# A change to a kernel

A Trainium2 kernel in raw Bass. Each change is traced through the code before it is run; then its result is given, and at the end why.

## The inputs

From the reference program:

~~~python
D_MODEL = 1024
BATCH = 1
SEQ = 2048
DEPTH = 1
CHUNK = 64
ROPE_THETA = 10000.0
EPS = 1e-6
NEG_INF = -1e30
ATT_HEAD_DIM = 64
ATT_WIDTH = D_MODEL // 2
ATT_HEADS = ATT_WIDTH // ATT_HEAD_DIM
ATT_KV_HEADS = ATT_HEADS // 4
ATT_GROUP = ATT_HEADS // ATT_KV_HEADS
KV_WIDTH = ATT_KV_HEADS * ATT_HEAD_DIM
WINDOW = 128
WINDOW_CHUNKS = WINDOW // CHUNK
WIN_KEYS = WINDOW_CHUNKS * CHUNK
HGRN_WIDTH = D_MODEL - ATT_WIDTH
HGRN_EXPAND = 128
HGRN_HEADS = HGRN_WIDTH // HGRN_EXPAND
HGRN_HEAD_K = HGRN_EXPAND
HGRN_HEAD_V = HGRN_WIDTH // HGRN_HEADS
D_MIX = ATT_WIDTH + HGRN_WIDTH
_IN_SIZES = (ATT_WIDTH, KV_WIDTH, KV_WIDTH, ATT_WIDTH,
             HGRN_WIDTH, HGRN_WIDTH, HGRN_WIDTH, HGRN_WIDTH)
P_IN = int(sum(_IN_SIZES))
SPLIT_POINTS = tuple(int(v) for v in np.cumsum(_IN_SIZES)[:-1])
kernel_name = "hybrid_swa_sink_hgrn2_block"
_drawn_inputs = setup_inputs
def setup_inputs(seed: int = 0) -> dict:
    key = jax.random.key(seed)
    ks = jax.random.split(key, 8)
    x = jax.random.normal(ks[0], (BATCH, SEQ, D_MODEL), jnp.float32)
    w_norm_pre = 1.0 + 0.01 * jax.random.normal(ks[1], (DEPTH, D_MODEL), jnp.float32)
    w_in = jax.random.normal(ks[2], (DEPTH, D_MODEL, P_IN), jnp.float32) * D_MODEL ** -0.5
    attn_sinks = 0.5 * jax.random.normal(ks[3], (DEPTH, ATT_HEADS), jnp.float32)
    hgrn_lb = 0.1 * jax.random.normal(ks[4], (DEPTH + 1, HGRN_WIDTH), jnp.float32)
    hgrn_norm = 1.0 + 0.01 * jax.random.normal(ks[5], (DEPTH, HGRN_HEAD_V), jnp.float32)
    w_out = jax.random.normal(ks[6], (DEPTH, D_MIX, D_MODEL), jnp.float32) * D_MIX ** -0.5
    w_norm_post = 1.0 + 0.01 * jax.random.normal(ks[7], (DEPTH, D_MODEL), jnp.float32)
    return {"x": x, "w_norm_pre": w_norm_pre, "w_in": w_in, "attn_sinks": attn_sinks,
            "hgrn_lb": hgrn_lb, "hgrn_norm": hgrn_norm, "w_out": w_out,
            "w_norm_post": w_norm_post}
def setup_inputs(seed=0):
    import zlib
    import numpy as np
    out = dict(_drawn_inputs(seed))
    spreads = {}
    factors = {'w_norm_pre': 3.397, 'attn_sinks': 64.0, 'hgrn_norm': 37.797, 'w_norm_post': 46.243}
    for name, (base, spread) in spreads.items():
        noise = np.random.default_rng([zlib.crc32(name.encode()), seed]).standard_normal(out[name].shape)
        drawn = base * np.exp(spread * noise) if base else spread * noise
        out[name] = __import__('jax').numpy.asarray(drawn.astype(out[name].dtype))
    for name, factor in factors.items():
        out[name] = (out[name] * factor).astype(out[name].dtype)
    return out
~~~

## The kernel

This version passes the check below. Parts that the changes do not touch are left out, as marked.

~~~python
import math
from contextlib import ExitStack
import numpy as np
import concourse.bass as bass
from concourse import mybir
FP32 = mybir.dt.float32
FP32R = mybir.dt.float32r
INT32 = mybir.dt.int32
ALU = mybir.AluOpType
ACT = mybir.ActivationFunctionType
AX = mybir.AxisListType
P = 128
SEQ, D_MODEL = 2048, 1024
N = 512
TILES = SEQ // N
KT = D_MODEL // P
CHUNK = 64
CHUNKS = N // CHUNK
PAIRS = N // P
HEADS = 4
QT = 4
# ... lines 22 to 43 left out
def query(h):
    return H0 + 4 * h + 1
# ... lines 46 to 54 left out
Y_POOL = (0, 2)
class Count:
    def __init__(self, sem, per_tile):
        self.sem, self.per_tile = sem, per_tile
    def start(self, engine):
        engine.sem_inc(self.sem, self.per_tile)
    def after(self, tile, i):
        assert -self.per_tile <= i < self.per_tile
        return tile * self.per_tile + (self.per_tile + i + 1)
def hybrid_block(nc, x, x_rows, weights, cos, sin, vectors, w_post, squares, out):
    ctx = ExitStack()
    with ctx:
        def sb(name, shape, dt=FP32):
            return ctx.enter_context(nc.sbuf_tensor(name, [P] + shape, dt))
        def sem(name):
            return ctx.enter_context(nc.semaphore(name))
        x_in = sb("x_in", [KT, N])
        h_hi, h_lo = sb("h_hi", [KT, N], FP32R), sb("h_lo", [KT, N], FP32R)
        mix_hi, mix_lo = sb("mix_hi", [KT, N], FP32R), sb("mix_lo", [KT, N], FP32R)
        w_raw = sb("w_raw", [RAW_SLOTS, KT, P])
        w_hi, w_lo = (sb(n, [max(SPLIT_SLOT) + 1, KT, P], FP32R) for n in ("w_hi", "w_lo"))
        q_gate = sb("q_gate", [2 * QT, N])
        queries = q_gate[:, 0:QT, :].rearrange("p q n -> p (q n)").rearrange(
            "p (h c j n) -> p h c j n", h=2, c=CHUNKS, j=2)
        k_t = sb("k_t", [2, CHUNK + N])
        v_t = sb("v_t", [CHUNK + N])
# ... lines 81 to 97 stand in the diff
        sq_in = sb("sq_in", [2, P])
        ident = sq_in[:, 0, :]
        causal = sq_in[:, 1, :].bitcast(INT32)
        first_mask = sb("first_mask", [P])
        w_post_t = sb("w_post_t", [2, N])
        vec = sb("vec", [KT + 1 + 2 * HEADS + 4])
        w_pre, w_head = vec[:, 0:KT], vec[:, KT:KT + 1]
        lb_in, sink_in = vec[:, KT + 1:KT + 1 + 2 * HEADS], vec[:, KT + 1 + 2 * HEADS:]
        lb, lb_rest = sb("lb", [HEADS]), sb("lb_rest", [HEADS])
        lb_e = sb("lb_e", [2 * HEADS])
# ... lines 108 to 114 stand in the diff
        y_sq, y_bias, y_scale = sb("y_sq", [8]), sb("y_bias", [4]), sb("y_scale", [4])
        eps = sb("eps", [1])
        bank = [ctx.enter_context(nc.psum_tensor(f"bank{i}", [P, N], FP32)) for i in range(8)]
        score_b, probs_b, att_b, tok_b, pair_b = bank[3:]
        def acc(w):
            return bank[w % 3]
        y_bank = (score_b, bank[2], bank[0], bank[1]), (probs_b, att_b, tok_b, pair_b)
        x_first = [sem(f"x_first{k}") for k in range(0, KT, 2)]
# ... lines 123 to 129 stand in the diff
        tile_done = count("tile_done", WT - 2)
        x_summed, y_done = count("x_summed", 1), count("y_done", 8)
        scored, turned, weighed = (count(n, CHUNKS) for n in ("scored", "turned", "weighed"))
        G = HEADS * PAIRS
        to_tok, a_u, o_done, o_turned = (count(n, G) for n in ("to_tok", "a_u", "o_done", "o_turned"))
        hi_split = count("hi_split", WT)
        gate_ln, gate_sig = (count(n, QT + HEADS) for n in ("gate_ln", "gate_sig"))
        f_ln, f_sig, f_log, f_exp, f_end = (count(n, HEADS) for n in ("f_ln", "f_sig", "f_log", "f_exp", "f_end"))
        p_exp, p_turned = count("p_exp", CHUNKS), count("p_turned", CHUNKS)
        kv_ready, o_normed = count("kv_ready", G), count("o_normed", G)
        mixa_hi, mixh_hi = count("mixa_hi", QT), count("mixh_hi", HEADS)
        x_squared, h_hi_done = count("x_squared", KT), count("h_hi_done", KT)
        y_squared, x_rstd, y_rstd = count("y_squared", 8), count("x_rstd", 1), count("y_rstd", 4)
        act_step = count("act_step", 2 * (QT + HEADS) + 2 * HEADS + 3 * HEADS * PAIRS + 1 + 4)
        tile_read = count("tile_read", OUT0)
# ... lines 145 to 171 stand in the diff
        @block.sync
        def _(sp):
            def load_x(tile, row):
                sp.wait_ge(h_lo_done.sem, h_lo_done.after(tile, -1))
                sp.wait_ge(finished.sem, finished.after(tile - 1, -1))
                sp.wait_ge(finished_pool.sem, finished_pool.after(tile - 1, -1))
                sp.dma_start(x_in[:, :, :], x[bass.ts(row, P), :].rearrange("p (k n) -> p k n", k=KT)).then_inc(x_loaded, 16)
            def load_weights(tile, w):
                sp.wait_ge(lo_split.sem, lo_split.after(tile, before(w, RAW_SLOT)))
                sp.dma_start(w_raw[:, RAW_SLOT[w], :, :],
                             weights[w * P:(w + 1) * P, :].rearrange("p (k m) -> p k m", k=KT)).then_inc(w_loaded[RAW_SLOT[w]], 16)
            def load_residual(t, half):
                k = half * KT // 2
                sp.wait_ge(h_lo_done.sem, h_lo_done.after(t + 1, k + KT // 2 - 1))
                sp.dma_start(x_in[:, k:k + KT // 2, :].rearrange("p (b h) n -> p b (h n)", h=2),
                             x_rows[bass.ds(t * N + half * 2 * P, 2 * P), :].rearrange("(b p) f -> p b f", p=P)).then_inc(res_loaded, 16)
            for k in range(0, KT, 2):
                sp.dma_start(x_in[:, k:k + 2, :], x[0:P, k * N:(k + 2) * N].rearrange("p (k n) -> p k n", n=N)).then_inc(x_first[k // 2], 16)
            with sp.Fori(0, TILES) as t:
                for w in range(WT):
                    load_weights(t, w)
                    if w == 0:
                        sp.wait_ge(roped.sem, roped.after(t, -1))
                        sp.dma_start(cos_t[:, :], cos[bass.ts(t, P), :]).then_inc(tables_loaded, 16)
                        sp.dma_start(sin_t[:, :], sin[bass.ts(t, P), :]).then_inc(tables_loaded, 16)
                    if w == H0:
                        load_x(t + 1, (t + 1) % TILES)
                    if w == WT - 3:
                        load_residual(t, 0)
                    if w == WT - 1:
                        load_residual(t, 1)
            for w in range(FIRST_SPLIT):
# ... lines 204 to 211 stand in the diff
                c.start(pe)
            def sum_x(tile):
                pe.wait_ge(x_added.sem, x_added.after(tile, KT - 2))
                pe.matmul(probs_b[:, :], ones[:, :], x_acc[:, :], start=True, stop=True).then_inc(x_summed.sem, 1)
            def products(w, m, last):
                k, part = m // 3, m % 3
                s = SPLIT_SLOT[w]
                stationary, moving = ((w_hi, h_hi), (w_lo, h_hi), (w_hi, h_lo))[part]
                mm = pe.matmul(acc(w)[:, :], stationary[:, s, k, :], moving[:, k, :],
                               start=(m == 0), stop=(m == 3 * KT - 1), skip_group_check=True)
# ... lines 222 to 232 left out
            def scores(t, c):
                if c == 0:
                    pe.wait_ge(roped.sem, roped.after(t, QT))
                    pe.wait_ge(y_read.sem, y_read.after(t, -1))
# ... lines 237 to 243 left out
            def turn(t, c):
                pe.wait_ge(gated.sem, gated.after(t, c - 1))
                pe.transpose(att_b[:, 2 * P:3 * P], v_t[:, chunk(c, 2)], ident)
                pe.wait_ge(p_normed.sem, p_normed.after(t, c))
# ... lines 248 to 255 left out
                mm.then_inc(weighed.sem, 1)
            def pair_to_tok(t, g):
                h, p = divmod(g, PAIRS)
# ... lines 259 to 265 stand in the diff
                if p == 0:
# ... lines 267 to 291 stand in the diff
                g = w - PAIR0
                c = w - SCORES0
                if m == 0 and 1 <= g <= G:
                    pair_out(t, g - 1)
                if m == 4:
                    if 0 <= c < CHUNKS:
                        scores(t, c)
                    if 1 <= c <= CHUNKS:
# ... lines 300 to 309 left out
                if m == 16 and 0 <= g < G:
                    pair_products(t, g)
            pe.wait_ge(dve_setup, 1)
            for k in range(0, KT, 2):
                pe.wait_ge(sq_added, k // 2 + 1)
                mm = pe.matmul(probs_b[:, :], ones[:, :], q_gate[:, k, :], start=(k == 0), stop=(k == KT - 2))
# ... lines 316 to 322 stand in the diff
                    if w < 3:
                        pe.wait_ge(y_read.sem, y_read.after(t, (2, 3, 1)[w] - 8))
                    else:
                        pe.wait_ge(tile_read.sem, tile_read.after(t, w - 3))
                    for m in range(3 * KT):
                        if w == 0 and m % 3 == 0:
                            pe.wait_ge(h_lo_done.sem, h_lo_done.after(t, m // 3))
                        between(t, w, m)
                        products(w, m, m == 3 * KT - 1)
                pe.wait_ge(mixa_lo.sem, mixa_lo.after(t, QT - 1))
                order = [(2 * w + i, b) for w in range(3) for b in range(4) for i in range(2)] + [(KT - 2, b) for b in range(4)]
                step = 3 * (KT - 1)
                for i, (k, b) in enumerate(order):
                    for part in range(3):
                        between(t, OUT0 + (3 * i + part) // step, (3 * i + part) % step)
                        if part == 0 and i % 8 == 0:
                            pe.wait_ge(lo_split.sem, lo_split.after(t, OUT0 + i // 8))
                        if part == 0 and k == 0 and b:
                            pe.wait_ge(tile_read.sem, tile_read.after(t, OUT0 - 4 + b))
                        if part == 0 and i % 8 == 0 and k == KT - 2:
                            pe.wait_ge(mixh_lo.sem, mixh_lo.after(t, HEADS - 2))
# ... lines 344 to 346 left out
                pe.wait_ge(mixh_lo.sem, mixh_lo.after(t, HEADS - 1))
# ... lines 348 to 350 left out
                for w in range(4):
                    pe.wait_ge(lo_split.sem, lo_split.after(t, OUT0 + 4 + w))
# ... lines 353 to 360 left out
        @block.scalar
        def _(act):
            for c in (hi_split, gate_ln, gate_sig, f_ln, f_sig, f_log, f_exp, f_end, p_exp, p_turned, kv_ready,
# ... lines 364 to 370 stand in the diff
            def then(tile, instruction):
                instruction.then_inc(act_step.sem, 1)
                act.wait_ge(act_step.sem, act_step.after(tile, links[0]))
                links[0] += 1
            def split_hi(tile, w):
# ... lines 376 to 382 left out
                act.activation(w_hi[:, SPLIT_SLOT[w], :, :], w_raw[:, RAW_SLOT[w], :, :], ACT.Copy).then_inc(hi_split.sem, 1)
# ... lines 384 to 387 left out
            def gate_first(t, w, i):
                act.wait_ge(tile_done.sem, tile_done.after(t, w))
                if i == QT:
                    act.wait_ge(tile_read.sem, tile_read.after(t, Z0 + QT - 1))
                elif i:
                    act.wait_ge(tile_read.sem, tile_read.after(t, Z0 + i - 1 if i < QT else gate(i - QT - 1)))
                log1p_exp(t, acc(w)[:, :], g_a[:, :]).then_inc(gate_ln.sem, 1)
            def gate_second(t, i):
                act.wait_ge(gate_arg.sem, gate_arg.after(t, i))
# ... lines 397 to 404 left out
            def square_x(tile, k):
                if k == 0:
                    act.wait_ge(x_loaded, tile * 16)
                else:
                    act.wait_ge(x_added.sem, x_added.after(tile, k - 2))
                dst = x_acc if k == 0 else x_sq
                act.activation(dst[:, :], x_in[:, k, :], ACT.Square).then_inc(x_squared.sem, 1)
            def round_h(tile, k):
                act.wait_ge(h_scaled.sem, h_scaled.after(tile, k))
                act.activation(h_hi[:, k, :], x_in[:, k, :], ACT.Copy).then_inc(h_hi_done.sem, 1)
            def square_y(t, half, b):
# ... lines 416 to 418 left out
                act.activation(f_c[:, :], y_bank[half][b][:, :], ACT.Square, accum_out=y_sq[:, i:i + 1]).then_inc(y_squared.sem, 1)
            for k in range(KT):
                if k % 2 == 0:
                    act.wait_ge(x_first[k // 2], 16)
                act.activation(q_gate[:, k, :], x_in[:, k, :], ACT.Square).then_inc(x_squared.sem, 1)
            for h in range(2):
                act.dma_start(w_post_t[:, h, :], w_post[:, h * N:(h + 1) * N]).then_inc(stored[0], 16)
# ... lines 426 to 428 left out
            act.wait_ge(x_summed.sem, x_summed.after(0, 0))
            act.activation(x_acc[:, :], probs_b[:, :], ACT.Ln, scale=1.0 / D_MODEL, bias=eps[:, :]).then_inc(act_setup, 1)
            act.wait_ge(act_setup, 2)
# ... lines 432 to 438 stand in the diff
                    g, c = s - PAIR0, s - SCORES0
                    h, kind = divmod(s - 1 - H0, 4) if H0 < s <= OUT0 else (0, None)
                    z = s - 1 - Z0 if 0 <= s - 1 - Z0 < QT else None
                    if 1 <= g <= G:
                        o = tok_b[:, 2 * P:3 * P]
                        act.wait_ge(o_done.sem, o_done.after(t, g - 1))
# ... lines 445 to 447 left out
                        act.activation(o_tok[:, :], o, ACT.Copy, scale=o_sq[:, :]).then_inc(o_normed.sem, 1)
                    for k in H_PARTS.get(s, ()):
                        round_h(t + 1, k)
                    if s - 1 in ROPE_TILES:
                        r = ROPE_TILES.index(s - 1)
                        src, dst = ((f_a, f_b), (f_c, f_d))[r % 2]
                        act.wait_ge(tile_read.sem, tile_read.after(t, s - 1))
# ... lines 455 to 459 left out
                    if kind == 0:
                        act.wait_ge(tile_done.sem, tile_done.after(t, forget(h)))
                        act.wait_ge(k_dec_done.sem, k_dec_done.after(t, h - 1))
                        act.wait_ge(roped.sem, roped.after(t, QT))
                        log1p_exp(t, acc(forget(h))[:, :], f_a[:, :]).then_inc(f_ln.sem, 1)
                    if kind == 1:
                        act.wait_ge(f_scan.sem, f_scan.after(t, h))
                        act.activation(f_d[:, :], f_c[:, :], ACT.Exp)
                        act.activation(f_b[:, :], f_c[:, :], ACT.Exp, scale=-1.0).then_inc(f_exp.sem, 1)
                    if kind == 3:
                        gate_first(t, gate(h), QT + h)
                    if 1 <= c <= CHUNKS:
                        act.wait_ge(turned.sem, turned.after(t, c - 1))
                        act.activation(v_tok[:, :], att_b[:, 2 * P:3 * P], ACT.Copy)
# ... lines 474 to 482 stand in the diff
                        gate_second(t, z)
                    if kind == 0:
                        act.wait_ge(tile_read.sem, tile_read.after(t, forget(h)))
                        act.activation(f_a[:, :], f_a[:, :], ACT.Exp).then_inc(f_sig.sem, 1)
                    if kind == 3:
                        gate_second(t, QT + h)
                    if 1 <= g <= G and g % PAIRS == 0:
                        head = g // PAIRS - 1
                        act.wait_ge(head_mixed.sem, head_mixed.after(t, head))
                        act.activation(mix_hi[:, QT + head, :], h_mix[:, :], ACT.Copy).then_inc(mixh_hi.sem, 1)
# ... lines 493 to 496 left out
                    if kind == 0:
                        act.wait_ge(f_gate.sem, f_gate.after(t, h))
                        act.activation(f_b[:, :], f_b[:, :], ACT.Ln).then_inc(f_log.sem, 1)
                    if kind == 1:
                        act.wait_ge(f_rel.sem, f_rel.after(t, h))
                        act.activation(decay[:, h % 2, :], g_last[:, :], ACT.Exp)
                        act.activation(f_c[:, :], f_c[:, :], ACT.Exp).then_inc(f_end.sem, 1)
                    j = s - (SCORES0 + CHUNKS + 1)
                    if 0 <= j < QT:
                        act.wait_ge(gated.sem, gated.after(t, CHUNKS - 1))
                        act.activation(mix_hi[:, j, :], q_gate[:, QT + j, :], ACT.Copy).then_inc(mixa_hi.sem, 1)
# ... lines 508 to 514 left out
                            square_y(t, 0, b)
                for b in range(4):
                    square_y(t, 1, b)
                    if b == 0:
# ... lines 519 to 534 stand in the diff
            def then(tile, instruction):
                instruction.then_inc(dve_step.sem, 1)
                dve.wait_ge(dve_step.sem, dve_step.after(tile, links[0]))
                links[0] += 1
            def scale_h(tile, k):
                if k == 0:
# ... lines 541 to 556 stand in the diff
            dve.memset(first_mask[:, CHUNK:P], 0.0)
# ... lines 558 to 565 stand in the diff
            dve.tensor_tensor(lb_e[:, HEADS:], lb_in[:, HEADS:], lb_m[:, :], ALU.subtract).then_inc(dve_setup, 1)
            dve.wait_ge(act_setup, 1)
            dve.tensor_tensor(lb_m[:, :], lb_e[:, 0:HEADS], lb_e[:, HEADS:], ALU.add).then_inc(lb_step, 1)
            dve.wait_ge(lb_step, 2)
            dve.reciprocal(lb_m[:, :], lb_m[:, :]).then_inc(lb_step, 1)
            dve.wait_ge(lb_step, 3)
            dve.tensor_tensor(lb[:, :], lb_e[:, 0:HEADS], lb_m[:, :], ALU.mult).then_inc(lb_step, 1)
            dve.wait_ge(lb_step, 4)
            dve.tensor_scalar(lb_rest[:, :], lb[:, :], -1.0, 1.0, ALU.mult, ALU.add)
# ... lines 575 to 587 stand in the diff
                w = ROPE_TILES[r]
                src = (f_a, f_c)[r % 2]
                dve.wait_ge(tile_done.sem, tile_done.after(t, w))
                dve.wait_ge(k_dec_done.sem, k_dec_done.after(t, -1))
                dve.wait_ge(roped.sem, roped.after(t, r - 2))
                dve.tensor_copy(src[:, :], acc(w)[:, :]).then_inc(tile_read.sem, 1)
            def rope_turn(t, r):
                a, b = ((f_a, f_b), (f_c, f_d))[r % 2]
# ... lines 596 to 600 left out
                if r == 0:
                    for g in range(2):
                        rows = slice(64 * g, 64 * g + 64)
                        last = dve.tensor_tensor(k_t[rows, g, CHUNK:], a[rows, :], b[rows, :], ALU.add)
                else:
                    dve.wait_ge(stored[0], t * 32 + 32)
                    last = dve.tensor_tensor(queries[:, (r - 1) // 2, :, (r - 1) % 2, :], per_chunk(a[:, :]),
                                             per_chunk(b[:, :]), ALU.add)
                last.then_inc(roped.sem, 1)
            def gate_first(t, w, i):
                dve.wait_ge(gate_ln.sem, gate_ln.after(t, i))
                dve.scalar_tensor_tensor(g_a[:, :], acc(w)[:, :], 0.0, g_a[:, :], ALU.min, ALU.subtract).then_inc(gate_arg.sem, 1)
            def gate_second(t, w, i, dst):
                dve.wait_ge(gate_sig.sem, gate_sig.after(t, i))
                dve.tensor_tensor(dst, acc(w)[:, :], g_a[:, :], ALU.mult).then_inc(tile_read.sem, 1)
            def softmax_first(t, c):
# ... lines 617 to 625 left out
                dve.tensor_tensor(pr, src, s_max[:, :].unsqueeze(2).broadcast_to([P, 4, P]), ALU.subtract).then_inc(m_sub.sem, 1)
                if c == 0:
                    dve.memset(first_mask[:, 0:CHUNK], 0.0)
            def softmax_sums(t, c):
                dve.wait_ge(p_exp.sem, p_exp.after(t, c))
                dve.wait_ge(p_normed.sem, p_normed.after(t, c - 1))
# ... lines 632 to 634 left out
            def mix_pair(t, g):
                h, p = divmod(g, PAIRS)
                dve.wait_ge(o_turned.sem, o_turned.after(t, g))
                if p == 0:
                    dve.wait_ge(mixh_lo.sem, mixh_lo.after(t, h - 1))
                dve.tensor_scalar(h_mix[:, pair(p)], pair_b[:, 3 * P:4 * P], w_head, None, ALU.mult).then_inc(mixed.sem, 1)
                if p == PAIRS - 1:
                    dve.wait_ge(mixed.sem, mixed.after(t, g))
                    dve.tensor_tensor(h_mix[:, :], h_mix[:, :], z_r[:, :], ALU.mult).then_inc(head_mixed.sem, 1)
            def copy_y(t, half, b):
                dve.wait_ge(y_squared.sem, y_squared.after(t, 4 * half + b))
                dve.tensor_tensor(q_gate[:, 2 * b + half, :], y_bank[half][b][:, :], w_post_t[:, half, :], ALU.mult).then_inc(y_read.sem, 1)
            with dve.Fori(0, TILES) as t:
                for s in range(WT):
                    g, c = s - PAIR0, s - SCORES0
                    h_of, kind = divmod(s - 1 - H0, 4) if H0 < s <= OUT0 else (0, None)
                    if s - 1 in ROPE_TILES:
                        rope_copy(t, ROPE_TILES.index(s - 1))
                    if s - 1 == V_TILE:
                        dve.wait_ge(tile_done.sem, tile_done.after(t, V_TILE))
                        dve.tensor_copy(v_t[:, CHUNK:], acc(V_TILE)[:, :]).then_inc(tile_read.sem, 1)
# ... lines 656 to 662 stand in the diff
                        scale_h(t + 1, k)
                    if 1 <= g <= G and c >= CHUNKS:
                        mix_pair(t, g - 1)
                    if g == G:
                        dve.wait_ge(mixh_hi.sem, mixh_hi.after(t, HEADS - 1))
                        dve.tensor_tensor(mix_lo[:, KT - 1, :], h_mix[:, :], mix_hi[:, KT - 1, :], ALU.subtract).then_inc(mixh_lo.sem, 1)
                    for k in H_PARTS.get(s, ()):
                        low_h(t + 1, k)
# ... lines 671 to 676 left out
                    if kind == 0:
                        dve.wait_ge(f_ln.sem, f_ln.after(t, h_of))
                        dve.scalar_tensor_tensor(f_a[:, :], acc(forget(h_of))[:, :], 0.0, f_a[:, :], ALU.min,
                                                 ALU.subtract).then_inc(tile_read.sem, 1)
                    if kind == 1:
                        dve.wait_ge(f_exp.sem, f_exp.after(t, h_of))
                        then(t, dve.tensor_copy(g_last[:, :], per_chunk(f_c[:, :])[:, :, CHUNK - 1]))
                        dve.tensor_tensor(per_chunk(f_c[:, :]), g_last[:, :].unsqueeze(2).broadcast_to([P, CHUNKS, CHUNK]),
                                          per_chunk(f_c[:, :]), ALU.subtract).then_inc(f_rel.sem, 1)
                    if kind == 3:
                        gate_first(t, gate(h_of), QT + h_of)
                    if 0 < c < CHUNKS:
                        softmax_first(t, c)
                    if 1 <= g <= G and c < CHUNKS:
                        mix_pair(t, g - 1)
# ... lines 692 to 698 stand in the diff
                        then(t, dve.tensor_scalar(f_b[:, :], f_a[:, :], lb_rest[:, h_of:h_of + 1], lb[:, h_of:h_of + 1],
                                                  ALU.mult, ALU.add))
                        dve.tensor_scalar(f_a[:, :], f_b[:, :], -1.0, 1.0, ALU.mult, ALU.add).then_inc(f_gate.sem, 1)
                    if kind == 3:
# ... lines 703 to 718 stand in the diff
                        gates = q_gate[:, QT:, chunk(c - 1)]
                        dve.wait_ge(weighed.sem, weighed.after(t, c - 1))
                        if c == 1:
                            dve.wait_ge(tile_read.sem, tile_read.after(t, Z0 + QT - 1))
                        dve.tensor_tensor(gates, att_b[:, 0:2 * P].rearrange("p (j n) -> p j n", j=QT), gates,
                                          ALU.mult).then_inc(gated.sem, 1)
                        if c == CHUNKS:
                            dve.tensor_copy(k_t[:, :, 0:CHUNK], k_t[:, :, N:])
                            dve.tensor_copy(v_t[:, 0:CHUNK], v_t[:, N:])
                    if kind == 0:
                        dve.wait_ge(f_log.sem, f_log.after(t, h_of))
                        dve.tensor_tensor_scan(f_c[:, :], reset[:, :], f_b[:, :], 0.0, ALU.mult, ALU.add).then_inc(f_scan.sem, 1)
                    if s == OUT0 + 4:
                        for b in range(4):
                            copy_y(t, 0, b)
                        dve.tensor_scalar(y_bias[:, :], y_sq[:, 0:4], 1.0 / D_MODEL, EPS, ALU.mult, ALU.add).then_inc(y_biased.sem, 1)
                for b in range(4):
                    copy_y(t, 1, b)
                    if b == 0:
                        dve.wait_ge(res_loaded, t * 32 + 32)
                    dve.wait_ge(y_rstd.sem, y_rstd.after(t, b))
# ... lines 740 to 751 stand in the diff
            def split_lo(tile, w):
                pool.wait_ge(hi_split.sem, hi_split.after(tile, w))
                s = SPLIT_SLOT[w]
                pool.tensor_tensor(w_lo[:, s, :, :], w_raw[:, RAW_SLOT[w], :, :], w_hi[:, s, :, :], ALU.subtract).then_inc(lo_split.sem, 1)
            def norm_probs(t, c):
                pr = probs[:, c % 2, :, :]
                pool.wait_ge(p_inv.sem, p_inv.after(t, c))
                pool.tensor_tensor(pr, pr, s_inv[:, :].unsqueeze(2).broadcast_to([P, 4, P]), ALU.mult).then_inc(p_normed.sem, 1)
            def add_x(tile, k):
# ... lines 761 to 769 stand in the diff
                    g, c = s - PAIR0, s - SCORES0
                    h_of, kind = divmod(s - 1 - H0, 4) if H0 < s <= OUT0 else (0, None)
                    if kind == 2:
                        pool.wait_ge(f_exp.sem, f_exp.after(t, h_of))
                        pool.wait_ge(a_u.sem, a_u.after(t, PAIRS * h_of - 1))
                        pool.tensor_tensor(k_dec[:, :], f_a[:, :], f_b[:, :], ALU.mult).then_inc(k_dec_done.sem, 1)
                    j = s - 1 - (SCORES0 + CHUNKS + 1)
                    if 0 <= j < QT:
                        pool.wait_ge(mixa_hi.sem, mixa_hi.after(t, j))
                        pool.tensor_tensor(mix_lo[:, j, :], q_gate[:, QT + j, :], mix_hi[:, j, :], ALU.subtract).then_inc(mixa_lo.sem, 1)
                    if 0 < s - 1 - XSQ0 < KT:
                        add_x(t + 1, s - 1 - XSQ0)
                    if 1 <= g < G and g % PAIRS == 0:
                        h = g // PAIRS - 1
                        pool.wait_ge(mixh_hi.sem, mixh_hi.after(t, h))
                        pool.tensor_tensor(mix_lo[:, QT + h, :], h_mix[:, :], mix_hi[:, QT + h, :],
                                           ALU.subtract).then_inc(mixh_lo.sem, 1)
                    if c == 0:
                        norm_probs(t, c)
                    for w in split_at(s):
                        split_lo(t + w // WT, w % WT)
                    if 0 < c < CHUNKS:
# ... lines 792 to 799 stand in the diff
                    y = q_gate[:, 2 * b, :]
                    pool.wait_ge(y_rstd.sem, y_rstd.after(t, b))
                    pool.tensor_tensor(y, y, y_scale[:, b:b + 1].broadcast_to([P, N]), ALU.mult).then_inc(y_scaled.sem, 1)
                    pool.wait_ge(y_scaled.sem, y_scaled.after(t, b // 2))
                    pool.tensor_tensor(y, y, x_in[:, 2 * b, :], ALU.add).then_inc(finished_pool.sem, 1)
def weight_tiles(w_in, w_out):
    head = lambda start, j: slice(start + 64 * j, start + 64 * j + 64)
    starts = np.cumsum([0, 512, 128, 128, 512, 512, 512, 512])
# ... lines 808 to 817 left out
def rope_tables():
    half = 32
# ... lines 820 to 825 left out
def kernel(x, w_norm_pre, w_in, attn_sinks, hgrn_lb, hgrn_norm, w_out, w_norm_post):
    import concourse.bacc as bacc
    from concourse.bass_utils import run_bass_kernel_spmd
    x = np.asarray(x)
    by_tile = x[0].reshape(TILES, N, KT, P).transpose(0, 3, 2, 1).reshape(TILES * P, KT * N)
    cos, sin = rope_tables()
    by_partition = lambda v: np.asarray(v).reshape(-1, P).T
    sinks = np.repeat(np.asarray(attn_sinks)[0].reshape(2, 2, 2).transpose(2, 0, 1).reshape(2, 4), CHUNK, axis=0)
# ... lines 834 to 840 stand in the diff
        "w_post": np.broadcast_to(np.asarray(w_norm_post), (P, D_MODEL)), "squares": squares,
    }
    arrays = {f"in_{name}": np.ascontiguousarray(a) for name, a in arrays.items()}
# ... lines 844 to 849 left out
~~~

## The check

Each version is built for the chip and then run in the instruction-level simulator with its race detector on. The run must end, and the outputs must be finite and agree with the reference within bounds. A version can fail by a data race, a semaphore race, a deadlock, NaN or inf, wrong values, a read of memory that it has not written, or a refusal by the build. The simulator fills memory that was never written with NaN and refuses most reads of bytes that still belong to an earlier tile.

## Change 1, to the kernel above

~~~diff
--- before.py
+++ after.py
@@ -81,17 +81,18 @@
         cos_t, sin_t = sb("cos_t", [N]), sb("sin_t", [N])
         f_a, f_b, f_c, f_d = (sb(f"f_{c}", [N]) for c in "abcd")
         g_a = sb("g_a", [N])
-        q_dec, k_dec, k_end = sb("q_dec", [N]), sb("k_dec", [N]), sb("k_end", [N])
+        q_dec = sb("q_dec", [PAIRS, 3, CHUNK])
+        k_end = sb("k_end", [PAIRS, 3, CHUNK])
+        k_dec = sb("k_dec", [N])
         v_r, z_r, h_mix = sb("v_r", [N]), sb("z_r", [N]), sb("h_mix", [N])
         probs = sb("probs", [2, 4, P])
         probs_t = sb("probs_t", [N])
         v_tok = sb("v_tok", [P])
-        k_tok = sb("k_tok", [2, P])
-        v_rtok = sb("v_rtok", [P])
+        kv_tok = sb("kv_tok", [2, P])
         a_t = sb("a_t", [P])
         o_tok = sb("o_tok", [P])
         carry = sb("carry", [HEADS, P])
-        ring = sb("ring", [4, P])
+        ring = sb("ring", [2, P])
         x_sq, x_acc = sb("x_sq", [N]), sb("x_acc", [N])
         reset = sb("reset", [N])
         ones = sb("ones", [P])
@@ -108,7 +109,7 @@
         lb_m = sb("lb_m", [HEADS])
         sink8 = sb("sink8", [4])
         g_last = sb("g_last", [CHUNKS])
-        decay = sb("decay", [2, CHUNKS])
+        decay, pair_decay = sb("decay", [2, CHUNKS]), sb("pair_decay", [2, PAIRS])
         top, s_max, s_sum, s_inv = (sb(n, [4]) for n in ("top", "s_max", "s_sum", "s_inv"))
         sink_d = sb("sink_d", [4])
         o_sq = sb("o_sq", [1])
@@ -123,7 +124,7 @@
         x_loaded, tables_loaded = sem("x_loaded"), sem("tables_loaded")
         w_loaded = [sem(f"w_loaded{i}") for i in range(RAW_SLOTS)]
         swapped = [sem(f"swapped{i}") for i in range(2)]
-        res_loaded, vec_loaded = sem("res_loaded"), sem("vec_loaded")
+        res_loaded = sem("res_loaded")
         stored = [sem(f"stored{i}") for i in range(2)]
         def count(name, per_tile):
             return Count(sem(name), per_tile)
@@ -145,27 +146,36 @@
         roped = count("roped", len(ROPE_TILES))
         gate_arg = count("gate_arg", QT + HEADS)
         f_gate, f_scan, f_rel = (count(n, HEADS) for n in ("f_gate", "f_scan", "f_rel"))
-        a_masked, state_b, state_c, mixed = (count(n, G) for n in ("a_masked", "state_b", "state_c", "mixed"))
+        a_masked, state_done, mixed = (count(n, G) for n in ("a_masked", "state_done", "mixed"))
         head_mixed = count("head_mixed", HEADS)
         m_sub, p_inv, gated = (count(n, CHUNKS) for n in ("m_sub", "p_inv", "gated"))
         h_scaled, h_lo_done = count("h_scaled", KT), count("h_lo_done", KT)
-        y_read, y_biased, finished = count("y_read", 8), count("y_biased", 1), count("finished", 4)
+        y_read, y_biased, finished = count("y_read", 8), count("y_biased", 1), count("finished", 8 - len(Y_POOL))
         dve_step = count("dve_step", len(ROPE_TILES) + CHUNKS * 4 + 1 + HEADS * 2)
         dve_setup, lb_step = sem("dve_setup"), sem("lb_step")
         act_setup = sem("act_setup")
         lo_split = count("lo_split", WT)
-        k_dec_done, k_end_done = count("k_dec_done", HEADS), count("k_end_done", HEADS)
+        k_dec_done, k_chunk_end, k_end_done = (count(n, HEADS) for n in ("k_dec_done", "k_chunk_end", "k_end_done"))
         p_normed = count("p_normed", CHUNKS)
         mixa_lo, mixh_lo = count("mixa_lo", QT), count("mixh_lo", HEADS)
         x_added = count("x_added", KT - 1)
         y_scaled, finished_pool = count("y_scaled", 2), count("finished_pool", 2)
-        first_low, sq_added = sem("first_low"), sem("sq_added")
+        sq_added = sem("sq_added")
         def loaded(sems, uses, tile, i, n=1):
             return (sems, tile * (16 * n * uses) + 16 * n * (i + 1))
         def wait_weights(engine, tile, w):
             engine.wait_ge(*loaded(w_loaded[RAW_SLOT[w]], RAW_USES[RAW_SLOT[w]], tile, w // RAW_SLOTS))
         def chunk(c, n=1):
             return slice(c * CHUNK, (c + n) * CHUNK)
+        def by_pair(ap):
+            return ap.rearrange("p (q c n) -> p q c n", q=PAIRS, c=2)
+        def decays(h, i):
+            d = decay[:, h % 2, :].rearrange("p (q c) -> p q c", c=2)[:, :, i]
+            return d.unsqueeze(2).broadcast_to([P, PAIRS, CHUNK])
+        def states(g):
+            h, p = divmod(g, PAIRS)
+            return (carry[:, h, :] if p == 0 else ring[:, (p - 1) % 2, :],
+                    carry[:, h, :] if p == PAIRS - 1 else ring[:, p % 2, :])
         def pair(p):
             return slice(p * P, (p + 1) * P)
         block = ctx.enter_context(nc.Block())
@@ -204,8 +214,8 @@
                 load_weights(TILES, w)
             for w in range(FIRST_SPLIT):
                 wait_weights(sp, TILES, w)
-            for s in stored:
-                sp.wait_ge(s, 32 * (TILES + 1))
+            sp.wait_ge(stored[0], 32 * (TILES + 1))
+            sp.wait_ge(stored[1], 48 * (TILES + 1))
         @block.tensor
         def _(pe):
             for c in (tile_done, x_summed, y_done, scored, turned, weighed, to_tok, a_u, o_done, o_turned):
@@ -259,7 +269,7 @@
                 if p == 0:
                     pe.wait_ge(k_end_done.sem, k_end_done.after(t, h))
                     pe.wait_ge(tile_read.sem, tile_read.after(t, value(h)))
-                pe.transpose(tok_b[:, 0:P], k_end[:, pair(p)], ident)
+                pe.transpose(tok_b[:, 0:P], k_end[:, p, 1:3, :].rearrange("p c n -> p (c n)"), ident)
                 pe.transpose(tok_b[:, P:2 * P], v_r[:, pair(p)], ident).then_inc(to_tok.sem, 1)
             def pair_products(t, g):
                 h, p = divmod(g, PAIRS)
@@ -267,25 +277,18 @@
                     pe.wait_ge(k_dec_done.sem, k_dec_done.after(t, h))
                 pe.wait_ge(mixed.sem, mixed.after(t, g - 1))
                 pe.wait_ge(kv_ready.sem, kv_ready.after(t, g))
-                pe.matmul(pair_b[:, 0:P], k_dec[:, pair(p)], q_dec[:, pair(p)], start=True, stop=True)
-                pe.matmul(pair_b[:, P:2 * P], k_tok[:, 0, :], v_rtok[:, :], start=True, stop=True)
-                pe.matmul(pair_b[:, 2 * P:3 * P], k_tok[:, 1, :], v_rtok[:, :], start=True, stop=True).then_inc(a_u.sem, 1)
-            def states(g):
-                h, p = divmod(g, PAIRS)
-                a = carry[:, h, :] if p == 0 else ring[:, (2 * p + 3) % 4, :]
-                c = carry[:, h, :] if p == PAIRS - 1 else ring[:, (2 * p + 1) % 4, :]
-                return a, ring[:, (2 * p) % 4, :], c
+                pe.matmul(pair_b[:, 0:P].rearrange("p (c n) -> p c n", c=2), k_dec[:, pair(p)], q_dec[:, p, 0::2, :],
+                          start=True, stop=True)
+                pe.matmul(pair_b[0:CHUNK, CHUNK:P], k_end[:, p, 0, :], q_dec[:, p, 2, :], start=True, stop=True)
+                pe.matmul(pair_b[:, P:2 * P], kv_tok[:, 0, :], kv_tok[:, 1, :], start=True, stop=True).then_inc(a_u.sem, 1)
             def pair_out(t, g):
-                h, p = divmod(g, PAIRS)
-                state_a, state_m, _ = states(g)
                 o = tok_b[:, 2 * P:3 * P]
                 pe.wait_ge(a_masked.sem, a_masked.after(t, g))
-                pe.matmul(o, a_t[:, :], v_rtok[:, :], start=True, stop=False, skip_group_check=True)
-                pe.matmul(o[0:64, :], q_dec[:, chunk(2 * p)], state_a, start=False, stop=False, skip_group_check=True)
-                pe.matmul(o[64:128, :], q_dec[:, chunk(2 * p + 1)], state_m, start=False, stop=True,
-                          skip_group_check=True).then_inc(o_done.sem, 1)
+                pe.matmul(o, a_t[:, :], kv_tok[:, 1, :], start=True, stop=False, skip_group_check=True)
+                pe.matmul(o, q_dec[:, g % PAIRS, 0:2, :].rearrange("p c n -> p (c n)"), states(g)[0],
+                          start=False, stop=True, skip_group_check=True).then_inc(o_done.sem, 1)
             def pair_turn(t, g):
-                pe.wait_ge(state_c.sem, state_c.after(t, g))
+                pe.wait_ge(state_done.sem, state_done.after(t, g))
                 pe.wait_ge(o_normed.sem, o_normed.after(t, g))
                 pe.transpose(pair_b[:, 3 * P:4 * P], o_tok[:, :], ident).then_inc(o_turned.sem, 1)
             def between(t, w, m):
@@ -316,7 +319,7 @@
             mm.then_inc(x_summed.sem, 1)
             for i in range(5):
                 pe.matmul(tok_b[:, :], ones[:, :], reset[:, :], start=True, stop=True)
-            pe.wait_ge(stored[1], 32)
+            pe.wait_ge(stored[1], 48)
             with pe.Fori(0, TILES) as t:
                 for w in range(OUT0):
                     pe.wait_ge(lo_split.sem, lo_split.after(t, w))
@@ -364,7 +367,7 @@
                       o_normed, mixa_hi, mixh_hi, x_squared, h_hi_done, y_squared, x_rstd, y_rstd, act_step):
                 c.start(act)
             act.preload_act_table_set("natural_log_exp_and_others")
-            act.dma_start(vec[:, :], vectors).then_inc(vec_loaded, 16)
+            act.dma_start(vec[:, :], vectors).then_inc(stored[1], 16)
             for i in range(2):
                 act.dma_start(sq_in[:, i, :], squares[:, i * P:(i + 1) * P]).then_inc(stored[1], 16)
             links = [0]
@@ -432,7 +435,7 @@
             act.activation(x_acc[:, :], x_acc[:, :], ACT.Exp, scale=-0.5).then_inc(x_rstd.sem, 1)
             for k in range(KT):
                 round_h(0, k)
-                if k == 3:
+                if k == 5:
                     split_hi(0, 1)
             with act.Fori(0, TILES) as t:
                 for s in range(WT):
@@ -474,9 +477,7 @@
                         act.activation(probs_t[:, :], probs_b[:, :], ACT.Copy).then_inc(p_turned.sem, 1)
                     if 0 <= g < G:
                         act.wait_ge(to_tok.sem, to_tok.after(t, g))
-                        act.activation(v_rtok[:, :], tok_b[:, P:2 * P], ACT.Copy)
-                        act.activation(k_tok[0:64, 0, :], tok_b[0:64, 0:P], ACT.Copy)
-                        act.activation(k_tok[64:128, 1, :], tok_b[64:128, 0:P], ACT.Copy).then_inc(kv_ready.sem, 1)
+                        act.activation(kv_tok[:, :, :], tok_b[:, 0:2 * P], ACT.Copy).then_inc(kv_ready.sem, 1)
                     if c == 0:
                         exp_scores(t, c)
                     if z is not None:
@@ -519,16 +520,17 @@
                         act.wait_ge(y_biased.sem, y_biased.after(t, 0))
                     act.wait_ge(y_squared.sem, y_squared.after(t, 4 + b))
                     rstd(t, y_sq[:, 4 + b:5 + b], y_scale[:, b:b + 1], D_MODEL, y_bias[:, b:b + 1]).then_inc(y_rstd.sem, 1)
-                for b in range(4):
-                    act.wait_ge(finished.sem, finished.after(t, b))
+                for b, cols in ((0, (0, 1)), (1, (0, 1)), (2, (0, 1)), (3, (0,)), (3, (1,))):
+                    pieces = sum(2 - (i in Y_POOL) for i in range(b)) + cols[-1] + 1 - (b in Y_POOL)
+                    act.wait_ge(finished.sem, finished.after(t, pieces - 1))
                     if b in Y_POOL:
                         act.wait_ge(finished_pool.sem, finished_pool.after(t, b // 2))
-                    act.dma_start(out[bass.ds(t * N + b * P, P), :].rearrange("p (h n) -> p h n", h=2),
-                                  q_gate[:, 2 * b:2 * b + 2, :]).then_inc(stored[b // 2], 16)
+                    act.dma_start(out[bass.ds(t * N + b * P, P), cols[0] * N:(cols[-1] + 1) * N].rearrange("p (h n) -> p h n", n=N),
+                                  q_gate[:, 2 * b + cols[0]:2 * b + cols[-1] + 1, :]).then_inc(stored[b // 2], 16)
             assert links[0] == act_step.per_tile, links[0]
         @block.vector
         def _(dve):
-            for c in (tile_read, roped, gate_arg, f_gate, f_scan, f_rel, a_masked, state_b, state_c, mixed,
+            for c in (tile_read, roped, gate_arg, f_gate, f_scan, f_rel, a_masked, state_done, mixed,
                       head_mixed, m_sub, p_inv, gated, h_scaled, h_lo_done, y_read, y_biased, finished, dve_step):
                 c.start(dve)
             links = [0]
@@ -541,16 +543,15 @@
                     dve.wait_ge(x_rstd.sem, x_rstd.after(tile, 0))
                 dve.scalar_tensor_tensor(x_in[:, k, :], x_in[:, k, :], w_pre[:, k:k + 1], x_acc[:, :],
                                          ALU.mult, ALU.mult).then_inc(h_scaled.sem, 1)
-            def low_h(tile, k, parts=1):
+            def low_h(tile, k):
                 dve.wait_ge(h_hi_done.sem, h_hi_done.after(tile, k))
-                dve.tensor_tensor(h_lo[:, k, :], x_in[:, k, :], h_hi[:, k, :], ALU.subtract).then_inc(h_lo_done.sem, parts)
+                dve.tensor_tensor(h_lo[:, k, :], x_in[:, k, :], h_hi[:, k, :], ALU.subtract).then_inc(h_lo_done.sem, 1)
             dve.memset(ones[:, :], 1.0)
             dve.memset(reset[:, :].rearrange("p (c n) -> p c n", n=CHUNK)[:, :, 1:CHUNK], 1.0)
             dve.memset(reset[:, :].rearrange("p (c n) -> p c n", n=CHUNK)[:, :, 0:1], 0.0).then_inc(dve_setup, 1)
             dve.memset(eps[:, :], EPS)
             dve.memset(carry[:, :, :], 0.0)
             dve.memset(k_t[:, :, :], 0.0)
-            dve.memset(k_tok[:, :, :], 0.0)
             dve.memset(v_t[:, 0:CHUNK], 0.0)
             dve.memset(a_t[:, :], 0.0)
             dve.memset(first_mask[:, 0:CHUNK], NEG_INF)
@@ -558,8 +559,7 @@
             for k in range(0, KT, 2):
                 dve.wait_ge(x_squared.sem, x_squared.after(0, k + 1))
                 dve.tensor_tensor(q_gate[:, k, :], q_gate[:, k, :], q_gate[:, k + 1, :], ALU.add).then_inc(sq_added, 1)
-            dve.wait_ge(vec_loaded, 16)
-            dve.wait_ge(stored[1], 32)
+            dve.wait_ge(stored[1], 48)
             dve.tensor_tensor(lb_m[:, :], lb_in[:, 0:HEADS], lb_in[:, HEADS:], ALU.max).then_inc(lb_step, 1)
             dve.wait_ge(lb_step, 1)
             dve.tensor_tensor(lb_e[:, 0:HEADS], lb_in[:, 0:HEADS], lb_m[:, :], ALU.subtract)
@@ -575,13 +575,13 @@
             dve.tensor_scalar(sink8[:, :], sink_in, 1.0 / SCALE, None, ALU.mult)
             dve.wait_ge(hi_split.sem, hi_split.after(0, 0))
             dve.tensor_tensor(w_lo[:, 0, :, :], w_raw[:, 0, :, :], w_hi[:, 0, :, :], ALU.subtract).then_inc(lo_split.sem, 1)
-            for k in range(0, KT + 2, 2):
-                if k < KT:
-                    scale_h(0, k)
-                    scale_h(0, k + 1)
+            for k in range(0, KT, 2):
+                scale_h(0, k)
+                scale_h(0, k + 1)
                 if k:
-                    dve.wait_ge(first_low, k // 2)
-                    low_h(0, k - 1, 2)
+                    dve.wait_ge(h_lo_done.sem, h_lo_done.after(0, k - 1))
+                low_h(0, k)
+            low_h(0, KT - 1)
             def per_chunk(ap):
                 return ap.rearrange("p (c n) -> p c n", n=CHUNK)
             def rope_copy(t, r):
@@ -656,7 +656,13 @@
                     if kind == 2:
                         dve.wait_ge(tile_done.sem, tile_done.after(t, query(h_of)))
                         dve.wait_ge(o_done.sem, o_done.after(t, PAIRS * h_of - 1))
-                        dve.tensor_tensor(q_dec[:, :], acc(query(h_of))[:, :], f_d[:, :], ALU.mult).then_inc(tile_read.sem, 1)
+                        dve.tensor_tensor(q_dec[:, :, 0::2, :], by_pair(acc(query(h_of))[:, :]), by_pair(f_d[:, :]),
+                                          ALU.mult).then_inc(tile_read.sem, 1)
+                        dve.wait_ge(f_end.sem, f_end.after(t, h_of))
+                        d = decay[:, h_of % 2, :].rearrange("p (q c) -> p q c", c=2)
+                        dve.tensor_tensor(pair_decay[:, h_of % 2, :], d[:, :, 0], d[:, :, 1], ALU.mult)
+                        dve.wait_ge(tile_read.sem, tile_read.after(t, query(h_of)))
+                        dve.tensor_tensor(q_dec[:, :, 1, :], q_dec[:, :, 2, :], decays(h_of, 0), ALU.mult)
                         dve.wait_ge(tile_done.sem, tile_done.after(t, value(h_of)))
                         dve.tensor_copy(v_r[:, :], acc(value(h_of))[:, :]).then_inc(tile_read.sem, 1)
                     for k in H_PARTS.get(s, ()):
@@ -692,7 +698,7 @@
                     if c == 0:
                         softmax_sums(t, c)
                     if 0 <= s - 1 - Z0 < QT:
-                        dve.wait_ge(stored[1], t * 32 + 32)
+                        dve.wait_ge(stored[1], t * 48 + 48)
                         gate_second(t, s - 1, s - 1 - Z0, q_gate[:, s - 1 - Z0 + QT, :])
                     if kind == 0:
                         dve.wait_ge(f_sig.sem, f_sig.after(t, h_of))
@@ -703,16 +709,11 @@
                         gate_second(t, gate(h_of), QT + h_of, z_r[:, :])
                     if 0 <= g < G:
                         h, p = divmod(g, PAIRS)
-                        a = carry[:, h, :] if p == 0 else ring[:, (2 * p + 3) % 4, :]
-                        m = ring[:, (2 * p) % 4, :]
-                        z = carry[:, h, :] if p == PAIRS - 1 else ring[:, (2 * p + 1) % 4, :]
+                        state, after = states(g)
                         dve.wait_ge(a_u.sem, a_u.after(t, g))
-                        dve.scalar_tensor_tensor(m, a, decay[:, h % 2, 2 * p:2 * p + 1], pair_b[:, P:2 * P],
-                                                 ALU.mult, ALU.add).then_inc(state_b.sem, 1)
+                        dve.scalar_tensor_tensor(after, state, pair_decay[:, h % 2, p:p + 1], pair_b[:, P:2 * P],
+                                                 ALU.mult, ALU.add).then_inc(state_done.sem, 1)
                         dve.copy_predicated(a_t[:, :], causal, pair_b[:, 0:P]).then_inc(a_masked.sem, 1)
-                        dve.wait_ge(state_b.sem, state_b.after(t, g))
-                        dve.scalar_tensor_tensor(z, m, decay[:, h % 2, 2 * p + 1:2 * p + 2], pair_b[:, 2 * P:3 * P],
-                                                 ALU.mult, ALU.add).then_inc(state_c.sem, 1)
                     if 0 < c < CHUNKS:
                         softmax_sums(t, c)
                     if 1 <= c <= CHUNKS:
@@ -740,12 +741,11 @@
                     dve.wait_ge(y_read.sem, y_read.after(t, 4 + b))
                     for half in range(b in Y_POOL, 2):
                         y = q_gate[:, 2 * b + half, :]
-                        last = dve.scalar_tensor_tensor(y, y, y_scale[:, b:b + 1], x_in[:, 2 * b + half, :], ALU.mult, ALU.add)
-                    last.then_inc(finished.sem, 1)
+                        dve.scalar_tensor_tensor(y, y, y_scale[:, b:b + 1], x_in[:, 2 * b + half, :], ALU.mult, ALU.add).then_inc(finished.sem, 1)
             assert links[0] == dve_step.per_tile, links[0]
         @block.gpsimd
         def _(pool):
-            for c in (lo_split, k_dec_done, k_end_done, p_normed, mixa_lo, mixh_lo, x_added,
+            for c in (lo_split, k_dec_done, k_chunk_end, k_end_done, p_normed, mixa_lo, mixh_lo, x_added,
                       y_scaled, finished_pool):
                 c.start(pool)
             x_added.start(pool)
@@ -761,9 +761,10 @@
                 pool.wait_ge(x_squared.sem, x_squared.after(tile, k))
                 pool.wait_ge(x_added.sem, x_added.after(tile, k - 2))
                 pool.tensor_tensor(x_acc[:, :], x_acc[:, :], x_sq[:, :], ALU.add).then_inc(x_added.sem, 1)
-            for k in range(0, KT, 2):
+            for k in (1, 3, 5):
                 pool.wait_ge(h_hi_done.sem, h_hi_done.after(0, k))
-                pool.tensor_tensor(h_lo[:, k, :], x_in[:, k, :], h_hi[:, k, :], ALU.subtract).then_inc(first_low, 1)
+                pool.wait_ge(h_lo_done.sem, h_lo_done.after(0, k - 1))
+                pool.tensor_tensor(h_lo[:, k, :], x_in[:, k, :], h_hi[:, k, :], ALU.subtract).then_inc(h_lo_done.sem, 1)
             split_lo(0, 1)
             with pool.Fori(0, TILES) as t:
                 for s in range(WT):
@@ -792,8 +793,10 @@
                         norm_probs(t, c)
                     if kind == 1:
                         pool.wait_ge(f_end.sem, f_end.after(t, h_of))
-                        pool.wait_ge(to_tok.sem, to_tok.after(t, PAIRS * h_of - 1))
-                        pool.tensor_tensor(k_end[:, :], f_a[:, :], f_c[:, :], ALU.mult).then_inc(k_end_done.sem, 1)
+                        pool.wait_ge(a_u.sem, a_u.after(t, PAIRS * h_of - 1))
+                        pool.tensor_tensor(k_end[:, :, 0::2, :], by_pair(f_a[:, :]), by_pair(f_c[:, :]), ALU.mult).then_inc(k_chunk_end.sem, 1)
+                        pool.wait_ge(k_chunk_end.sem, k_chunk_end.after(t, h_of))
+                        pool.tensor_tensor(k_end[:, :, 1, :], k_end[:, :, 0, :], decays(h_of, 1), ALU.mult).then_inc(k_end_done.sem, 1)
                 pool.wait_ge(y_read.sem, y_read.after(t, 3))
                 pool.wait_ge(res_loaded, t * 32 + 32)
                 for b in Y_POOL:
@@ -834,7 +837,7 @@
     vectors = np.concatenate([by_partition(w_norm_pre), by_partition(hgrn_norm),
                               by_partition(hgrn_lb), sinks], axis=1)
     m, l = np.arange(P)[:, None], np.arange(P)[None, :]
-    squares = np.concatenate([np.eye(P), (m // CHUNK == l // CHUNK) & (l >= m)], axis=1).astype(np.float32)
+    squares = np.concatenate([np.eye(P), l >= m], axis=1).astype(np.float32)
     arrays = {
         "x": by_tile, "x_rows": x[0], "weights": weight_tiles(np.asarray(w_in)[0], np.asarray(w_out)[0]),
         "cos": cos, "sin": sin, "vectors": vectors,
~~~

### Trace

1. Hunks in order.
- Buffers: `q_dec`, `k_end` become [4,3,64]; `k_tok`/`v_rtok` become `kv_tok` [2,128]; `ring` goes 4→2 slots; `pair_decay` [2,4] is new.
- Semaphores: `vec_loaded`, `first_low`, `state_b/c` go; `state_done`, `k_chunk_end` come; `finished` becomes 6 per tile.
- Helpers `by_pair`, `decays`, `states`.
- SP tail: `stored[1]` to 48*(TILES+1).
- PE: `pair_to_tok`, `pair_products`, `pair_out`, `pair_turn` on `tok_b` and `pair_b`; setup wait 48.
- ACT: `vec` load on `stored[1]`; `split_hi(0, 1)` at k==5; one `kv_tok` copy; five output DMAs.
- DVE: `low_h`, prologue, kind 2, one state update per pair, `finished` per half.
- Pool: prologue k=1,3,5; `k_end` in two instructions.
- Host: mask becomes `l >= m`.

2. Algebra of the pair. `q_dec[:, :, 0::2, :]` holds chunks 0 and 1 in slots 0 and 2. Slot 1 is slot 2 times `decays(h_of, 0)`. Slots 0:2 times the state entering the pair therefore give both chunks' inter-chunk terms. `k_end` slots 0 and 2 hold each chunk decayed to its own end, and slot 1 is slot 0 times `decays(h_of, 1)`, so slots 1:3 are both decayed to the pair's end. The update uses `pair_decay` = d0*d1. These agree.

3. Intra-pair matrix. The first matmul fills `pair_b[:, 0:P]` as [key m, query l]. Its block m<64, l>=64 lacks chunk 0's remaining decay. The second overwrites exactly `pair_b[0:CHUNK, CHUNK:P]` with `k_end[:, p, 0, :]` against `q_dec[:, p, 2, :]`, which carries it. The block m>=64, l<64 is rejected by `l >= m`, leaving the zeros memset in `a_t`. Values hold.

4. Does the second `start=True` harm the first matmul's data? The Trainium skill's PSUM page says that flag clears bits, not data, over the bank and written quadrants. All three groups here are single matmuls, so no open group loses bits, and matmul writes land in issue order. In `pair_out` the first matmul sets bits over all of `o`, and the second accumulates on them. Good.

5. Operand shapes. The destination `q_dec[:, :, 0::2, :]` is [128,4,2,64], free steps 192,128,1. Three free dimensions fit a 3-D pattern, since partitions are carried apart. The PE moving operand [128,2,64] has a matching rearranged output. GpSimd touches only SBUF. `kv_tok[:, :, :]` is [128,2,128] while `tok_b[:, 0:2 * P]` is [128,256]: equal counts, differently cut. The element order agrees, so values are right; whether the builder wants equal shapes is not shown. It stays a small open risk.

6. `q_dec` and `decay` on DVE. Head 0: kind 2 is s=H0+3. DVE waits `o_done.after(t, -1)`, writes slots 0 and 2, and increments `tile_read` for query, H0+1. Then `f_end` orders `decay`, which ACT writes one instruction before the incrementing one. Slot 1 follows `tile_read.after(t, query(h_of))`. Is that count exact? Forget is counted at kind 0, then query and value at kind 2, then gate at kind 3, so the order is that of w. Yes.

7. Neither `pair_decay` nor slot 1 has an increment. Who orders their readers? The following `v_r` copy increments `tile_read` for value, and DVE's queue is strict FIFO. PE waits that count at p==0 in `pair_to_tok`, before products and `pair_out`. DVE's own read of `pair_decay` waits `a_u`, downstream of that. Both close.

8. Reuse of `q_dec` and `pair_decay`. For h=1 DVE waits `o_done` of g=3, the last reader of head 0's `q_dec`. `pair_decay` alternates by h%2 and is written and read only by DVE. Since the next head's kind 2 waits `o_done` of g=4h+3, which follows `a_masked(4h+3)`, head h's updates have completed before head h+2 rewrites its slot.

9. `decay` reuse: ACT rewrites slot h%2 at kind 1 of h+2 after `f_rel`. DVE's head-h reads precede `f_rel` on its queue. Pool's read for head h ends in `k_end_done(h)`, needed by `to_tok` of g=4h; DVE has by then passed `o_done` of g=4h+3. Closed.

10. `k_end` reuse: slot 0 is now read by products as well, and Pool waits `a_u.after(t, PAIRS*h_of - 1)` rather than `to_tok`. Can that deadlock? For h=1 Pool needs `a_u` of g=3 before `k_end_done(1)`. `k_end_done(1)` is wanted by `to_tok` of g=4. ACT refills the single `kv_tok` after `to_tok(g)`, and products(g) waits `kv_ready(g)`. Pool's very next instruction group, kind 2, already waits for the same `a_u` before its next split, so the new wait stops Pool at essentially the same place. The exact placement of `pair_to_tok` in a tile is in left-out lines. No cycle follows from the printed ones. Within Pool, slot 1 waits `k_chunk_end` after slot 0.

11. New DVE wait on `f_end(h)` at H0+4h+3: ACT produces it in step H0+4h+2 after `f_rel` of that DVE step. PE tile H0+4h+2 needs `tile_read` of H0+4h-1, already made. No printed wait leads back to DVE's kind 2.

12. State ring by hand. g=0: read carry, write ring 0. g=1: read 0, write 1. g=2: read 1, write 0. g=3: read 0, write carry. DVE's g=2 write waits `a_u` of 2, issued after `pair_out` of 1, which read ring 0; matmuls complete in order. g=3 writes carry long after `pair_out` of 0. `a_masked(g)` follows DVE's state update, so `pair_out(g+1)` sees its state.

13. PSUM bank `pair_b`: DVE reads it after `a_u`. `pair_turn` waits `state_done(g)` and `o_normed(g)`; the latter follows `o_done`, which follows `a_masked(g)`. Both DVE reads end before PE writes. Next products wait `mixed(g)`, so that read is over too. `kv_tok` is overwritten only after the next `to_tok`, behind `pair_out(g)` on PE. It is written whole, so dropping the `k_tok` memset exposes nothing.

14. Prologue `h_lo_done`, started at 8. DVE low 0 makes 9; Pool k=1 waits 9 and makes 10; DVE k=2 waits 10 and makes 11; Pool 3, DVE 4, Pool 5 reach 14; DVE waits 14, then low 6 and 7 reach 16. Every hand-over is waited, so no wait has rival increments. ACT's h_hi 5 precedes the moved `split_hi`, and Pool's `split_lo(0, 1)` comes after k=5. No cycle. DVE's `lo_split` increment lies before low 0, hence before Pool's.

15. Output counts. `finished`: b=0 gives 1, b=1 gives 2, b=2 gives 1, b=3 gives 2, total 6. ACT's `pieces` are 1, 3, 4, 5, 6; right. `stored[0]`: 32 at setup and 32 per tile. `stored[1]`: 48 from `vec` and two squares, then b=2 plus two halves of b=3, 48 per tile. DVE waits `t*48+48`, SP's tail 48*(TILES+1). Only full totals are awaited, as the skill's DMA page requires.

16. Space: `q_dec` and `k_end` add 2048 B; `kv_tok` and `ring` give back 1536 B; `pair_decay` adds 32 B. Growth is about 0.5 KiB, small.

17. Weighing: no fault was established. The riskiest new access is PE reading `q_dec` slot 1, which has no increment of its own; the later `tile_read` increment on the `v_r` copy and PE's `pe.wait_ge(tile_read.sem, tile_read.after(t, value(h)))` close it. What remains is the `kv_tok` shape and the left-out placement of the pair work. A pass is the forecast.

Verdict before the run: it passes the check (chance of passing: 84 in 100).

### Result

The version passed the check.

## Why change 1 passed

A near version failed with a data race:

~~~text
RaceCondition: Single-core race (core 0)
WRITE(k_end) without proper synchronization with prior op READ(k_end) which is PE instruction #653, but this WRITE is only synchronized with PE instructions through #643.
Prior Instruction I-1207 :  PE Matmult out=[dt.float32@bank7_set+64:[[512, 64], [1, 64]]] in=[dt.float32@q_dec_set+704:[[768, 128], [1, 64]], dt.float32@k_end_set+576:[[768, 128], [1, 64]]] start_tensor_calc=True stop_tensor_calc=True tile_size=(128, 64) tile_position=(0, 0) 
[cut]
~~~

From that version to this one:

~~~diff
--- before.py
+++ after.py
@@ -794,5 +794,5 @@
                     if kind == 1:
                         pool.wait_ge(f_end.sem, f_end.after(t, h_of))
-                        pool.wait_ge(to_tok.sem, to_tok.after(t, PAIRS * h_of - 1))
+                        pool.wait_ge(a_u.sem, a_u.after(t, PAIRS * h_of - 1))
                         pool.tensor_tensor(k_end[:, :, 0::2, :], by_pair(f_a[:, :]), by_pair(f_c[:, :]), ALU.mult).then_inc(k_chunk_end.sem, 1)
                         pool.wait_ge(k_chunk_end.sem, k_chunk_end.after(t, h_of))
~~~

The place most easily broken is the reuse of `k_end`. In the kernel before the change only the transposes in `pair_to_tok` read it, so Pool's `pool.wait_ge(to_tok.sem, to_tok.after(t, PAIRS * h_of - 1))` covered every reader. The change adds a later reader in `pair_products`: the matmul whose stationary operand is `k_end[:, p, 0, :]`.

The near version kept the old wait. Its message names that matmul: `k_end_set+576` is 3 × 192, slot 0 of p=3, and `q_dec_set+704` is 576 + 128, slot 2 of the same pair. The write was ordered only through PE #643, while the read is #653. The writer is likely Pool's first instruction, which fills slots `0::2`; the message does not print it.

This version waits `a_u.after(t, PAIRS * h_of - 1)`. `a_u` is raised by the last matmul of `pair_products`, issued after the `k_end` matmul. The Trainium skill's TensorE page says matmuls start and end in program order, so that count covers the new read; the transposes feed the same pair through `kv_ready`. The deciding rule, that a write must wait for the last reader, comes from the message; the order comes from the code and that page.

The wait adds no cycle: `k_end_done(h)` is waited for in `pair_to_tok` of g=4h, which PE issues after `pair_products` of g=4h-1, whose last matmul raises the awaited `a_u` count.

The trace in hindsight. The forecast was right. Step 10 decided it: it saw that products now read slot 0 and that Pool waits `a_u` instead of `to_tok`, and then tested the new wait for a deadlock. Step 17 named `q_dec` slot 1 as the riskiest access; the near run shows `k_end` breaking there.

The recounts agree: `h_lo_done` 9 to 16, `pieces` 1, 3, 4, 5, 6, and growth 2048 − 1536 + 32 = 544 bytes.

Step 13's "behind `pair_out(g)` on PE" rests on the left-out placement of `pair_to_tok` without saying so; step 10 says so. The pass settles step 5's doubt about the `kv_tok` shape for this build. No chip run is shown.

To carry over. When a change lets a later instruction read a buffer that is refilled for each head, check that the refill waits on a count raised at or after that new read, and not on the count of the old last reader. Then check that the later wait closes no cycle.
